# A change to a kernel

A Trainium2 kernel in Tile for eight cores. Each change is traced through the code before it is run; then its result is given, and at the end why.

## The inputs

From the reference program:

~~~python
D_MODEL = 2048
BATCH = 1
SEQ = 256
DEPTH = 1
PLE_DIM = 256
GDN_HEADS = 8
GDN_DK = 128
GDN_DV = 128
GDN_CONV = 4
GDN_CHUNK = 64
MOBA_HEADS = 8
MOBA_DH = 128
MOBA_BLOCK = 256
MOBA_TOPK = 3
MOBA_Q_BLOCK = 64
D_FF = -(-8 * D_MODEL // (3 * 256)) * 256
RMS_EPS = 1e-6
GDN_QK_W = GDN_HEADS * GDN_DK
GDN_V_W = GDN_HEADS * GDN_DV
MOBA_W = MOBA_HEADS * MOBA_DH
MIX_W = GDN_V_W + MOBA_W
IN_SPLITS = (GDN_QK_W, GDN_QK_W, GDN_V_W, GDN_V_W, GDN_HEADS, GDN_HEADS, MOBA_W, MOBA_W, MOBA_W)
IN_W = sum(IN_SPLITS)
CONV_W = 2 * GDN_QK_W + GDN_V_W
kernel_name = "hybrid_gdn_moba_parallel_heads"
_drawn_inputs = setup_float32
def setup_float32(seed: int = 0) -> dict:
    key = jax.random.key(0)
    ks = jax.random.split(key, 20)
    f32 = jnp.float32
    nrm = lambda k, shape, s: jax.random.normal(k, shape, f32) * s
    gain = lambda k, shape: 1.0 + 0.02 * jax.random.normal(k, shape, f32)
    dt = jnp.exp(jax.random.uniform(ks[6], (DEPTH, GDN_HEADS), f32, np.log(1e-3), np.log(1e-1)))
    return {
        "x": jax.random.normal(ks[0], (BATCH, SEQ, D_MODEL), f32),
        "p": jax.random.normal(ks[1], (DEPTH, BATCH, SEQ, PLE_DIM), f32),
        "attn_norm": gain(ks[2], (DEPTH, D_MODEL)),
        "w_in": nrm(ks[3], (DEPTH, D_MODEL, IN_W), D_MODEL ** -0.5),
        "conv_w": nrm(ks[4], (DEPTH, CONV_W, GDN_CONV), GDN_CONV ** -0.5),
        "A_log": jnp.log(jax.random.uniform(ks[5], (DEPTH, GDN_HEADS), f32, 1.0, 16.0)),
        "dt_bias": dt + jnp.log(-jnp.expm1(-dt)),
        "gdn_norm": gain(ks[7], (DEPTH, GDN_DV)),
        "q_norm": gain(ks[8], (DEPTH, MOBA_DH)),
        "k_norm": gain(ks[9], (DEPTH, MOBA_DH)),
        "w_o": nrm(ks[10], (DEPTH, MIX_W, D_MODEL), MIX_W ** -0.5),
        "ffn_norm": gain(ks[11], (DEPTH, D_MODEL)),
        "w_gate": nrm(ks[12], (DEPTH, D_MODEL, D_FF), D_MODEL ** -0.5),
        "w_up": nrm(ks[13], (DEPTH, D_MODEL, D_FF), D_MODEL ** -0.5),
        "w_down": nrm(ks[14], (DEPTH, D_FF, D_MODEL), D_FF ** -0.5),
        "ple_norm": gain(ks[15], (DEPTH, D_MODEL)),
        "w_ple_gate": nrm(ks[16], (DEPTH, D_MODEL, D_MODEL), D_MODEL ** -0.5),
        "w_ple_proj": nrm(ks[17], (DEPTH, PLE_DIM, D_MODEL), PLE_DIM ** -0.5),
    }
def setup_float32(seed=0):
    import zlib
    import numpy as np
    out = dict(_drawn_inputs(seed))
    spreads = {}
    factors = {'attn_norm': 4.014,
     'gdn_norm': 7.059,
     'q_norm': 8.0,
     'k_norm': 8.0,
     'ffn_norm': 12.793,
     'ple_norm': 200.0,
     'p': 8.0,
     'w_ple_gate': 8.0,
     'w_ple_proj': 8.0}
    for name, (base, spread) in spreads.items():
        noise = np.random.default_rng([zlib.crc32(name.encode()), seed]).standard_normal(out[name].shape)
        drawn = base * np.exp(spread * noise) if base else spread * noise
        out[name] = __import__('jax').numpy.asarray(drawn.astype(out[name].dtype))
    for name, factor in factors.items():
        out[name] = (out[name] * factor).astype(out[name].dtype)
    return out
def setup_inputs():
    return {k: jnp.asarray(v).astype(jnp.bfloat16) for k, v in setup_float32(0).items()}
~~~

## The kernel

This version passes the check below. Parts that the changes do not touch are left out, as marked.

~~~python
from concourse import mybir, bass
from concourse.libnrt import PhysicalAddress
from concourse.replica_groups import get_dma_mask_from_physical, logical_to_physical_core_id
BF = mybir.dt.bfloat16
F16 = mybir.dt.float16
F32 = mybir.dt.float32
ACTF = mybir.ActivationFunctionType
ALU = mybir.AluOpType
AX = mybir.AxisListType
E8 = ("core_a", "core_b", "hbm")
GRP = [list(range(8))]
NEG = -1.0e30
def input_shard_spec():
    return {
        "A_log": (None, E8),
        "dt_bias": (None, E8),
        "w_o": (None, None, E8),
        "w_gate": (None, None, E8),
        "w_up": (None, None, E8),
        "w_down": (None, E8, None),
        "w_ple_gate": (None, None, E8),
        "w_ple_proj": (None, None, E8),
        "ffn_norm": (None, E8),
    }
PACE = 6
ORDER = """
# ... lines 27 to 47 left out
BANKS = """
# ... lines 49 to 51 left out
ALT = """
# ... lines 53 to 58 left out
NWARM = 3
NW0 = 2
WG_ = (5, 7)
AG_ = (6,)
def kernel(tc, ins, outs):
# ... lines 64 to 66 left out
        def __init__(self, key, eng):
            self.key, self.eng = key, eng
        def __getattr__(self, m):
            def f(*a, **k):
                ops.append((self.key, getattr(self.eng, m), a, k))
            return f
    V, S, P, T = Rec("V", nc.vector), Rec("S", nc.scalar), Rec("P", nc.gpsimd), Rec("T", nc.tensor)
# ... lines 74 to 78 left out
    with tc.sbuf_pool(name="sb", bufs=1) as sb:
# ... lines 80 to 83 left out
        banks = [ps1.tile([128, 512], F32, name=f"bank{i}") for i in range(8)]
        nbank = []
        bank_of = [int(w) for w in BANKS.split()]
        def bank(tag, n=512, dt=F32):
            nbank.append(tag)
            t = banks[bank_of[len(nbank) - 1]]
            return t[:, 0:n] if dt == F32 else t[:].bitcast(dt)[:, 0:n]
        def v3(ap, a):
            return ap.rearrange("p (a b) -> p a b", a=a)
        def dma(o, i):
            return nc.sync.dma_start(out=o, in_=i)
        xt = [sa.tile([128, 2048], BF, name=f"x{h}") for h in range(2)]
        arow = sa.tile([16, 128], BF, name="arow")
        w16 = sa.tile([128, 16, 16], BF, name="w16")
        alog = sa.tile([128, 2], BF, name="alog")
        convw = sa.tile([128, 3, 4], BF, name="convw")
        def load_in(name, base, parts=1):
            t = sa.tile([128, 16, 128], BF, name=name)
            n = 16 // parts
            for q in range(parts):
                dma(t[:, q * n:(q + 1) * n, :], win[q * n * 128:(q + 1) * n * 128, bass.ds(pid * 128 + base, 128)].rearrange("(k p) c -> p k c", p=128))
            return t
# ... lines 106 to 120 left out
        qkg = sb.tile([128, 2], BF, name="qkg")
        gdn_n = sb.tile([128, 1], BF, name="gdn_n")
        fnorm = sb.tile([128, 2], BF, name="fnorm")
        prow = sb.tile([16, 128], BF, name="prow")
        xown = sb.tile([128, 2, 256], BF, name="xown")
# ... lines 126 to 136 left out
        SYNC = mybir.DependencyInfo(mybir.DependencyClass.Sync, mybir.DependencyReason.DATA)
        def wdma(o, i, gates=()):
            d = nc.sync.dma_start(out=o, in_=i)
            for g in gates:
                tc.add_manual_dep(d.ins, g.name, SYNC, reason="let the exchange go first")
            if len(pace) >= PACE:
                tc.add_manual_dep(d.ins, pace[-PACE].ins.name, SYNC, reason="pace the weight stream")
            pace.append(d)
        w_o = sb.tile([128, 16, 256], BF, name="w_o")
        for q in range(2):
            wdma(w_o[:, q * 8:(q + 1) * 8, :], ins["w_o"][0][q * 1024:(q + 1) * 1024, :].rearrange("(k p) c -> p k c", p=128))
        wpp = sb.tile([128, 2, 256], BF, name="wpp")
        pt = sb.tile([128, 2, 256], BF, name="pt")
        CH = 352
        wg = [sb.tile([128, 16, CH], BF, name=f"wg{c}") for c in range(2)]
        wu = [sb.tile([128, 16, CH], BF, name=f"wu{c}") for c in range(2)]
        def ffn_load(c, a, b, gates=()):
            if c == 2:
                wdma(wpp[:], ins["w_ple_proj"][0].rearrange("(k p) c -> p k c", p=128), gates)
                wdma(pt[:], ins["p"][0, 0].rearrange("(h p) c -> p h c", p=128), gates)
                return
            n = (2, 4)[c]
            for i in range(a, b):
                kh = i // 2
                nm, t = (("w_gate", wg[c]), ("w_up", wu[c]))[i % 2]
                wdma(t[:, kh * n:(kh + 1) * n, :], ins[nm][0][kh * n * 128:(kh + 1) * n * 128, c * CH:(c + 1) * CH].rearrange("(k p) c -> p k c", p=128), gates if i - a < PACE else ())
        ffn_load(0, 0, 2)
        behind = {"o0": [(0, 2, 4)], "o1": [(0, 4, 5)], "h0": [(0, 5, 8)], "h1": [(0, 8, 16), (2, 0, 0), (1, 0, 8)]}
        ENG = mybir.EngineType
        def tile(shape, dt, name):
            return sa.tile(shape, dt, name=name)
        zb = tile([128, 512], BF, "zb")
        V.memset(zb[:], 0.0)
        mh = sb.tile([128, 16], F32, name="mh")
        V.memset(mh[:], -0.5)
        spd = sb.tile([128, 1], F32, name="spd")
        S.activation(out=spd[:], in_=mh[:, 0:1], func=ACTF.Softplus)
        ones32 = sb.tile([128, 128], F32, name="ones32")
# ... lines 175 to 185 left out
        idb = sb.tile([128, 128], BF, name="idb")
        id32 = sb.tile([128, 128], F32, name="id32")
        triu = tile([128, 128], F16, "triu")
        id16 = sb.tile([128, 128], F16, name="id16")
        id16x = sb.tile([128, 128], F16, name="id16x")
# ... lines 191 to 194 left out
        def sel(o, i, cmp, fill, step, cm, base=0, pat=None):
            P.affine_select(out=o, in_=i, pattern=pat or [[step, 128]], compare_op=cmp, fill=fill, base=base, channel_multiplier=cm)
        sel(idb[:], oneb[:], ALU.is_equal, 0.0, -1, 1)
        def warm(n):
            wm = bank("tp")
            for _ in range(n):
                T.matmul(wm, lhsT=zb[:, 0:128], rhs=zb[:], start=True, stop=True)
# ... lines 202 to 205 left out
        V.tensor_scalar(out=id16x[:], in0=idb[:], scalar1=16.0, scalar2=None, op0=ALU.mult)
        def f32of(t, n, name):
            o = sb.tile([128, n], F32, name=name)
            V.tensor_copy(o[:], t)
            return o
        def powm(o, i, n):
            P.tensor_tensor(out=o, in0=i, in1=mh[:, 0:n], op=ALU.pow)
        def rsq(o, ssq, n, inv, eps, name):
            t = sb.tile([128, n], F32, name=name)
            V.tensor_scalar(out=t[:], in0=ssq, scalar1=inv, scalar2=eps, op0=ALU.mult, op1=ALU.add)
            powm(o, t[:], n)
        def ts(eng, o, i, s1, s2=None, op0=ALU.mult, op1=ALU.mult):
            if s2 is None:
                eng.tensor_scalar(out=o, in0=i, scalar1=s1, scalar2=None, op0=op0)
                if recording and eng is V and op0 == ALU.mult:
                    alt[len(ops) - 1] = ("S", nc.scalar.activation, (), dict(out=o, in_=i, func=ACTF.Copy, scale=s1))
            else:
                eng.tensor_scalar(out=o, in0=i, scalar1=s1, scalar2=s2, op0=op0, op1=op1)
        def cp(eng, o, i):
            if eng is S:
                S.copy(out=o, in_=i)
            else:
                eng.tensor_copy(o, i)
            if recording:
                alt[len(ops) - 1] = ("V", nc.vector.tensor_copy, (o, i), {}) if eng is S else ("S", nc.scalar.copy, (), dict(out=o, in_=i))
        nscr = []
        def ssum(eng, o, i):
            nscr.append(tile([128, 128], BF, f"scr{len(nscr)}"))
            if eng is V:
                V.scalar_tensor_tensor(out=nscr[-1][:], in0=i, scalar=1.0, in1=i, op0=ALU.mult, op1=ALU.mult, accum_out=o)
            else:
                S.activation(out=nscr[-1][:], in_=i, func=ACTF.Square, accum_out=o)
        def mm(o, a, b, extra=None):
            T.matmul(o, lhsT=a, rhs=b, start=True, stop=extra is None)
            if extra is not None:
                T.matmul(o, lhsT=id16[:], rhs=extra, start=False, stop=True)
        E_ = (V, S)
# ... lines 243 to 256 left out
        def dgs(ci):
            for i in range(4 * ci, 4 * ci + 4):
                P.tensor_scalar(out=dg[:, i, :], in0=idb[:], scalar1=cwf[:, i:i + 1], scalar2=None, op0=ALU.mult)
# ... lines 260 to 262 left out
        alf = sb.tile([128, 2], F32, name="alf")
        P.tensor_copy(alf[:], alog[:])
        bap = bank("pj", 4)
        def ba_mm(h, a, b):
            for k in range(a, b):
                T.matmul(bap[:, 2 * h:2 * h + 2], lhsT=xnT[:, k, h * 128:(h + 1) * 128], rhs=wba[:, k, :], start=k == 0, stop=k == 15)
# ... lines 269 to 286 left out
        V.tensor_tensor(out=ssx[:], in0=ssp[:, 0, :], in1=ssp[:, 1, :], op=ALU.add)
# ... lines 288 to 304 left out
        def sc_(eng, o, i, s1):
            S.activation(out=o, in_=i, func=ACTF.Copy, scale=s1)
            alt[len(ops) - 1] = ("V", nc.vector.tensor_scalar, (), dict(out=o, in0=i, scalar1=s1, scalar2=None, op0=ALU.mult))
        bc2 = lambda m: m.unsqueeze(1).to_broadcast([128, 2, 128])
        H = (slice(0, 128), slice(128, 256))
        def pch(w, both=False, h=0):
            pj = bank("pj", 256 if both else 128)
            for k in range(16):
                T.matmul(pj, lhsT=w[:, k, :], rhs=xnT[:, k, :] if both else xnT[:, k, H[h]], start=k == 0, stop=k == 15)
            return pj
        def ptok(w, h):
            pj = bank("pj", 128)
            for k in range(16):
                T.matmul(pj, lhsT=xnT[:, k, H[h]], rhs=w[:, k, :], start=k == 0, stop=k == 15)
            return pj
# ... lines 320 to 328 left out
        sel(lo[:], none16[:], ALU.is_gt, 0.0, -1, 1)
        P.tensor_tensor(out=mOff[:], in0=lo[:], in1=mP[:, 0, :], op=ALU.subtract)
        dgs(2)
        evx = tile([128, 2], F32, "evx")
# ... lines 333 to 363 left out
        for i, (op, sg) in enumerate(((ALU.max, -1.0), (ALU.min, 1.0))):
            for h in range(2):
                ts(V, d12[:, i, h, :], gBp[:, h, :], gc[:, h:h + 1], 0.0, op0=ALU.subtract, op1=op)
            S.activation(out=E12[:, i], in_=d12[:, i], func=ACTF.Exp, scale=sg)
        eB = tile([128, 128], F16, "eB")
# ... lines 369 to 376 left out
        V.tensor_tensor(out=dPP[:, :, 1, :], in0=E12[:, 1], in1=bc2(mP[:, 1, :]), op=ALU.mult)
        V.tensor_tensor(out=dPP[:, :, 0, :], in0=E12[:, 0], in1=bc2(mP[:, 0, :]), op=ALU.mult)
# ... lines 379 to 381 left out
        def conv_tok(w, nm, ci):
            pj = pch(w, both=True)
            V.tensor_tensor(out=raws[nm][:, 3:259], in0=pj, in1=rB[:], op=ALU.mult)
            cv = v3(bank("ch", 256), 2)
            for h in range(2):
                for j in range(4):
                    T.matmul(cv[:, h, :], lhsT=raws[nm][:, h * 128 + j:h * 128 + j + 128], rhs=dg[:, ci * 4 + j, :], start=j == 0, stop=j == 3)
            th = tile([128, 2, 128], F32, f"th{nm}")
            S.activation(out=th[:], in_=cv, func=ACTF.Tanh, scale=0.5)
            s2 = tile([128, 2, 128], F16, f"s2{nm}")
            V.scalar_tensor_tensor(out=s2[:], in0=th[:], scalar=1.0, in1=cv, op0=ALU.add, op1=ALU.mult)
            return s2
# ... lines 394 to 426 left out
        def mm_add(h, o, ps, a, b):
            if h == 0:
                mm(ps, a, b)
                V.tensor_tensor(out=o, in0=ps, in1=b, op=ALU.add)
            else:
                mm(ps, a, b, b)
                cp(S, o, ps)
        for h in range(2):
            e = E_[h]
            G = v3(bank("ch", 256), 2)
            mm(G[:, 0, :], kT[:, h, 1, :], kT[:, h, 0, :])
            mm(G[:, 1, :], kT[:, h, 0, :], kT[:, h, 1, :])
            PP = tile([128, 2, 128], F16, f"P1_{h}")
            V.tensor_tensor(out=PP[:], in0=G, in1=dPP[:, h], op=ALU.mult)
            MO = tile([128, 128], F16, f"MO_{h}")
            V.tensor_tensor(out=MO[:], in0=G[:, 0, :], in1=dM[:, h, :], op=ALU.mult)
            Y = tile([128, 128], F16, f"Y1_{h}")
            P.tensor_tensor(out=Y[:], in0=PP[:, 1, :], in1=id16[:], op=ALU.add)
            for lev in range(3):
# ... lines 446 to 455 left out
                PP, Y = P2, Y2
# ... lines 457 to 460 left out
            N = tile([128, 2, 128], F16, f"N1_{h}")
# ... lines 462 to 464 left out
            X = tile([128, nb], F16, f"X0_{h}")
            cp(e, X[:], px)
            for lev in range(3):
# ... lines 468 to 478 left out
                N, X = N2, X2
# ... lines 480 to 500 left out
        gnh = sb.tile([128, 1], F32, name="gnh")
        ts(P, gnh[:], gnf[:], 0.5)
        ones16b = sb.tile([128, 1], BF, name="onesb")
        V.memset(ones16b[:], 1.0)
        def tok_ssq(src, name):
            s_ = tile([128, 128], BF, f"tsq{name}")
            S.activation(out=s_[:], in_=src, func=ACTF.Square)
            p = bank("ch", 1)
            T.matmul(p, lhsT=s_[:], rhs=ones16b[:], start=True, stop=True)
            return p
# ... lines 511 to 533 left out
        osend = [sb.tile([128, 2, 128], F16, name=f"osend{h}") for h in range(2)]
        og = [sb.tile([128, 8, 2, 128], F16, name=f"og{h}") for h in range(2)]
# ... lines 536 to 558 left out
        SC = 128 ** -0.5
# ... lines 560 to 571 left out
        V.scalar_tensor_tensor(out=vm[:], in0=ssm[:], scalar=1.0 / 128, in1=evx[:], op0=ALU.mult, op1=ALU.add)
# ... lines 573 to 579 left out
        for h in range(2):
# ... lines 581 to 595 left out
            mx = tile([128, 1], F32, f"mx{h}")
            V.reduce_max(out=mx[:], in_=scp[:, 0:nk], axis=AX.X)
            nm = tile([128, 1], F32, f"nm{h}")
            ts(V, nm[:], mx[:], rqs[:], -1.0)
            pr = tile([128, 256], F32, f"pr{h}")
            sm = tile([128, 1], F32, f"smx{h}")
            S.activation(out=pr[:, 0:nk], in_=scp[:, 0:nk], func=ACTF.Exp, bias=nm[:], scale=rqs[:], accum_out=sm[:])
            rs = tile([128, 1], F32, f"rs{h}")
            V.reciprocal(rs[:], sm[:])
            pn = tile([128, 256], F16, f"pn{h}")
            ts(V, pn[:, 0:nk], pr[:, 0:nk], rs[:])
            tpp = v3(bank("ch", nk, F16), h + 1)
            for kk in range(h + 1):
                T.transpose(tpp[:, kk, :], pn[:, kk * 128:(kk + 1) * 128], id16[:])
            pT = tile([128, 2, 128], F16, f"pT{h}")
            cp(S, pT[:, 0:h + 1, :], tpp)
            pv = ptok(w_mv, h)
            if h == 0:
                ts(V, mv[:, 0, :], pv, rx[:, 0:1])
            else:
                sc_(S, mv[:, 1, :], pv, rx[:, 1:2])
            po = bank("ch", 128)
            for kk in range(h + 1):
                T.matmul(po, lhsT=mv[:, kk, :], rhs=pT[:, kk, :], start=kk == 0, stop=kk == h)
            cp(E_[h], osend[h][:, 1, :], po)
        def xchg(dst, src, stream, a2a, small=False):
            with tc.collective(replica_groups=GRP, shared_outs=[dst], sems=1, stream=stream) as cc:
                (recv,) = cc.sems
                if a2a:
                    inc = cc.remote_dma_broadcast_einops(dst, src, remote_sem=recv, rearrange="R p S f -> S p R f")
                else:
                    inc = cc.remote_dma_broadcast_einops(dst, src, remote_sem=recv, repeat="R p f -> S p R f")
                cc.wait_inc(recv, inc, acquire=[dst])
        def exchange(dst, src, stream, a2a=False, small=False):
            if emitted:
                xchg(dst, src, stream, a2a)
            else:
                ops.append(("X", xchg, (dst, src, stream, a2a, small), {}))
                wr[len(ops) - 1] = [i for i in range(len(ops) - 1) if ops[i][0] != "X" and out_of(ops[i]) == src.tensor.name]
        def out_of(o):
            w = o[3]["out"] if "out" in o[3] else o[2][0]
            return w.tensor.name
        wr = {}
        emitted = []
        def tile2(shape, dt, name):
            return sb.tile(shape, dt, name=name)
        bk = bank
        for h in range(2):
            exchange(og[h][:].rearrange("p r t c -> p r (t c)"), osend[h][:].rearrange("p t c -> p (t c)"), f"o{h}")
        fnf = tile2([128, 2], F32, "fnf")
        ts(V, fnf[:], fnorm[:], 1.0 / 16)
        pnf = tile2([128, 2], F32, "pnf")
        ts(V, pnf[:], fnorm[:], 1.0 / 1024)
        ptT = tile2([128, 2, 2, 128], BF, "ptT")
        pp05 = tile2([128, 2, 256], F16, "pp05")
        h1 = tile2([128, 2, 2, 128], F32, "h1")
        hss = [tile2([128, 2], F16, f"hss{h}") for h in range(2)]
        hsg = [tile2([128, 8, 2], F16, f"hsg{h}") for h in range(2)]
        hs_ = [tile2([128, 256], F16, f"hsend{h}") for h in range(2)]
        hg = [tile2([128, 8, 256], F16, f"hg{h}") for h in range(2)]
        sqt = [tile2([128, 2, 128], BF, f"sqt{h}") for h in range(2)]
        def ssq_out(psrc, dst, q):
            for j in range(2):
                S.activation(out=q[:, j, :], in_=psrc(j), func=ACTF.Square)
            pss = bk("pd", 1)
            for j in range(2):
                T.matmul(pss, lhsT=q[:, j, :], rhs=ones16b[:], start=j == 0, stop=j == 1)
            hl = dst.bitcast(BF)
            V.tensor_copy(hl[:, 0:1], pss)
            V.tensor_tensor(out=hl[:, 1:2], in0=pss, in1=hl[:, 0:1], op=ALU.subtract)
        def rnorm(src, scale, name):
            ss = tile2([128, 1], F32, f"nss{name}")
            V.reduce_sum(out=ss[:], in_=src.bitcast(BF), axis=AX.XY)
            t = tile2([128, 1], F32, f"nrt{name}")
            ts(V, t[:], ss[:], 1.0 / 2048, 1e-6, op1=ALU.add)
            r = tile2([128, 1], F32, f"nr{name}")
            powm(r[:], t[:], 1)
            rs = tile2([128, 2], F32, f"nrs{name}")
            ts(V, rs[:, 0:1], r[:], 0.5 * scale)
            ts(V, rs[:, 1:2], r[:], r[:], 0.5 * scale * scale / 16.0)
            return rs
        pgu = {}
        def gu(c, h, k0, k1):
            if k0 == 0:
                pgu[c, h] = (bk("pg", CH), bk("pu", CH))
            pg, pu = pgu[c, h]
            for k in range(k0, k1):
                lhs = hg[h][:, k // 2, (k % 2) * 128:(k % 2 + 1) * 128]
                T.matmul(pg, lhsT=lhs, rhs=wg[c][:, k, :], start=k == 0, stop=k == 15)
                T.matmul(pu, lhsT=lhs, rhs=wu[c][:, k, :], start=k == 0, stop=k == 15)
        rf = []
        for h in range(2):
            for j in range(2):
                pw = bank("ch", 128)
                for t in range(2):
                    for r in range(8):
                        T.matmul(pw, lhsT=w_o[:, t * 8 + r, j * 128:(j + 1) * 128], rhs=og[h][:, r, t, :], start=t == 0 and r == 0, stop=False)
                T.matmul(pw, lhsT=xown[:, h, j * 128:(j + 1) * 128], rhs=idb[:], start=False, stop=True)
                if j == 0:
                    sc_(S, hs_[h][:, 0:128], pw, fnf[:, 0:1])
                    cp(V, h1[:, h, 0, :], pw)
                else:
                    ts(V, hs_[h][:, 128:256], pw, fnf[:, 1:2])
                    cp(S, h1[:, h, 1, :], pw)
            exchange(hg[h][:], hs_[h][:], f"h{h}")
            ssq_out(lambda j: h1[:, h, j, :], hss[h][:], sqt[h])
            exchange(hsg[h][:], hss[h][:], f"o{h}", small=True)
            rf.append(rnorm(hsg[h][:], 16.0, f"f{h}"))
        for h in range(2):
            gu(0, h, 0, 16)
        order = [int(w) for w in ORDER.split()]
        for w in ALT.split():
            ops[int(w)] = alt[int(w)]
        ENGS = {ENG.PE, ENG.Activation, ENG.DVE}
        ms2_cm = tc.manual_schedule(engines=ENGS | {ENG.Pool})
        ms2_cm.__enter__()
        done = {}
        for i in order:
            key, f, a, k = ops[i]
            if key == "X" and not emitted:
                emitted.append(True)
                ms2_cm.__exit__(None, None, None)
                ms2_cm = tc.manual_schedule(engines=ENGS | {ENG.SP})
                ms2_cm.__enter__()
            done[i] = f(*a, **k)
            if key == "X" and not a[4]:
                for piece in behind[a[2]]:
                    ffn_load(*piece, gates=[done[j].ins for j in wr[i]])
        recording.clear()
        V, S, P, T = nc.vector, nc.scalar, nc.gpsimd, nc.tensor
        E_ = (V, S)
        sa_cm.__exit__(None, None, None)
        sc_cm = tc.sbuf_pool(name="sc", bufs=1, reuse_waits="tile")
        sc = sc_cm.__enter__()
        wd = [sc.tile([128, 3, 2048], BF, name=f"wd{c}") for c in range(2)]
        wpg = sc.tile([128, 16, 256], BF, name="wpg")
        def tile2(shape, dt, name):
            return sc.tile(shape, dt, name=name)
        turn = {}
        def bk(tag, n=512, dt=F32):
            i = turn[tag] = turn.get(tag, -1) + 1
            t = banks[{"pg": (0, 2), "pu": (1, 3), "tp": (4, 5), "pd": (6, 7)}[tag][i % 2]]
            return t[:, 0:n] if dt == F32 else t[:].bitcast(dt)[:, 0:n]
        def warm2(n):
            if n:
                wm = bk("tp")
                for _ in range(n):
                    T.matmul(wm, lhsT=w_o[:, 0, 0:128], rhs=w_o[:, 0:2, :].rearrange("p a b -> p (a b)"), start=True, stop=True)
        actT = [tile2([128, 6, 128], F16, f"actT{h}") for h in range(2)]
        acs = {}
        def act(c, h):
            pg, pu = pgu[c, h]
            tg = tile2([128, CH], F32, f"tg{h}{c}")
            S.activation(out=tg[:], in_=pg, func=ACTF.Tanh, scale=rf[h][:, 0:1])
            a1 = tile2([128, CH], F32, f"a1{h}{c}")
            V.scalar_tensor_tensor(out=a1[:], in0=tg[:], scalar=1.0, in1=pg, op0=ALU.add, op1=ALU.mult)
            ac = tile2([128, CH], F16, f"ac{h}{c}")
            V.scalar_tensor_tensor(out=ac[:], in0=a1[:], scalar=rf[h][:, 1:2], in1=pu, op0=ALU.mult, op1=ALU.mult)
            acs[c, h] = ac
        def actr(c, h):
            ac = acs[c, h]
            tp = v3(bk("tp", 384, F16), 3)
            for i, n in enumerate((128, 128, 96)):
                T.transpose(tp[0:n, i, :], ac[:, i * 128:i * 128 + n], id16[:])
            V.tensor_copy(actT[h][:, c * 3:c * 3 + 2, :], tp[:, 0:2, :])
            S.copy(out=actT[h][0:96, c * 3 + 2, :], in_=tp[0:96, 2, :])
        for c in range(2):
            for q in range(2):
                wdma(wd[c][:, q, :], ins["w_down"][0][c * CH + q * 128:c * CH + (q + 1) * 128, :])
            wdma(wd[c][0:96, 2, :], ins["w_down"][0][c * CH + 256:c * CH + 352, :])
        for q in range(2):
            wdma(wpg[:, q * 8:(q + 1) * 8, :], ins["w_ple_gate"][0][q * 1024:(q + 1) * 1024, :].rearrange("(k p) c -> p k c", p=128))
        act(0, 0)
        act(0, 1)
        tpps = []
        for h in range(2):
            tpps.append(v3(bk("tp", 256, BF), 2))
            for k in range(2):
                T.transpose(tpps[h][:, k, :], pt[:, h, k * 128:(k + 1) * 128], idb[:])
            V.tensor_copy(ptT[:, h], tpps[h])
        gu(1, 0, 0, 3)
        actr(0, 0)
        tpn = bk("tp", 16, BF)
        T.transpose(tpn, prow[:], idb[0:16, 0:16])
        pn16 = tile2([128, 16], F32, "pn16")
        ts(V, pn16[:], tpn, 1.0 / 64)
        for h in range(2):
            ppj = bk("pd", 256)
            for k in range(2):
                T.matmul(ppj, lhsT=ptT[:, h, k, :], rhs=wpp[:, k, :], start=k == 0, stop=k == 1)
            S.activation(out=pp05[:, h, :], in_=ppj, func=ACTF.Copy, scale=1.0 / 32)
        gu(1, 0, 3, 9)
        actr(0, 1)
        gu(1, 0, 9, 16)
        act(1, 0)
        gu(1, 1, 0, 7)
        actr(1, 0)
        gu(1, 1, 7, 16)
        act(1, 1)
        part0 = tile2([128, 8, 256], F16, "part0")
        recv0 = tile2([128, 8, 256], F16, "recv0")
        part1 = [tile2([128, 8, 128], F16, f"part1{j}") for j in range(2)]
        recv1 = [tile2([128, 8, 128], F16, f"recv1{j}") for j in range(2)]
        wpn = tile2([128, 16, 256], F16, "wpn")
        hg20 = tile2([128, 8, 256], F16, "hgb0")
        hg21 = [tile2([128, 8, 128], F16, f"hgb1{j}") for j in range(2)]
        hs2s = [tile2([128, 1], F32, f"hsbs{h}") for h in range(2)]
        hg2s = [tile2([128, 8, 1], F32, f"hgbs{h}") for h in range(2)]
        h2p = [tile2([128, 256], F32, f"h2p{h}") for h in range(2)]
        h2t = [tile2([128, 2, 128], F16, f"h2_{h}") for h in range(2)]
        sqk = [tile2([128, 2, 128], BF, f"sqk{h}") for h in range(2)]
        fin = [tile2([128, 8, 256], BF, f"fin{h}") for h in range(2)]
        h1s = tile2([128, 2, 2, 128], F32, "h1s")
        P.tensor_scalar(out=h1s[:], in0=h1[:], scalar1=1.0 / 16, scalar2=None, op0=ALU.mult)
        h2b = [None, None]
        def scale_w(ks):
            for k in ks:
                ts(V, wpn[:, k, :], wpg[:, k, :], pn16[:, k:k + 1])
        def down0(q):
            pd = bk("pd", 512)
            for i in range(6):
                n = 96 if i % 3 == 2 else 128
                T.matmul(pd, lhsT=actT[0][0:n, i, :], rhs=wd[i // 3][0:n, i % 3, q * 512:(q + 1) * 512], start=i == 0, stop=i == 5)
            cp(V if q % 2 == 0 else S, part0[:, 2 * q:2 * q + 2, :].rearrange("p a b -> p (a b)"), pd)
        def down1(j, s0, ns, e, tag, mid=None):
            pd = bk(tag, ns * 128)
            for i in range(6):
                if i == 4 and mid:
                    mid()
                n = 96 if i % 3 == 2 else 128
                w = wd[i // 3][0:n, i % 3, :].rearrange("p (s j c) -> p j s c", s=8, j=2)[:, j, s0:s0 + ns, :]
                T.matmul(v3(pd, ns), lhsT=actT[1][0:n, i, :], rhs=w, start=i == 0, stop=i == 5)
            cp(e, part1[j][:, s0:s0 + ns, :], v3(pd, ns))
        def h2res(h, j, ph):
            V.scalar_tensor_tensor(out=h2t[h][:, j, :], in0=ph, scalar=1.0 / 16, in1=h1s[:, h, j, :], op0=ALU.mult, op1=ALU.add)
        def h2tok(h, js=(0, 1, 2)):
            for j in js:
                if j == 2:
                    continue
                if j == 0:
                    h2b[h] = bk("pg", 256)
                T.matmul(h2b[h][:, j * 128:(j + 1) * 128], lhsT=h2t[h][:, j, :], rhs=id16x[:], start=True, stop=True)
            if 2 in js:
                V.scalar_tensor_tensor(out=h2p[h][:], in0=pp05[:, h, :], scalar=16.0, in1=h2b[h], op0=ALU.mult, op1=ALU.add)
        def ssq_sq(h, js=(0, 1)):
            for j in js:
                S.activation(out=sqk[h][:, j, :], in_=h2t[h][:, j, :], func=ACTF.Square, scale=16.0)
        def ssq_mm(h):
            pss = bk("tp", 1)
            for j in range(2):
                T.matmul(pss, lhsT=sqk[h][:, j, :], rhs=ones16b[:], start=j == 0, stop=j == 1)
            return pss
        def ssq_x(h, pss):
            V.tensor_copy(hs2s[h][:], pss)
            exchange(hg2s[h][:], hs2s[h][:], f"gs{h}")
        def rn(h):
            ss = tile2([128, 1], F32, f"nssp{h}")
            V.reduce_sum(out=ss[:], in_=hg2s[h][:], axis=AX.XY)
            t = tile2([128, 1], F32, f"nrtp{h}")
            ts(V, t[:], ss[:], 2.0 ** -29, 1e-6 * 2.0 ** -18, op1=ALU.add)
            r = tile2([128, 1], F32, f"nrp{h}")
            powm(r[:], t[:], 1)
            return r
        def out_half(h, pg, rp):
            tg = tile2([128, 256], F16, f"tgp{h}")
            S.activation(out=tg[:], in_=pg, func=ACTF.Tanh, scale=rp[:, 0:1])
            m = tile2([128, 256], F16, f"mp{h}")
            V.tensor_tensor(out=m[:], in0=tg[:], in1=pp05[:, h, :], op=ALU.mult)
            ob = tile2([128, 256], BF, f"ob{h}")
            V.scalar_tensor_tensor(out=ob[:], in0=m[:], scalar=16.0, in1=h2p[h][:], op0=ALU.mult, op1=ALU.add)
            return ob
        def out_send(h, ob):
            with tc.collective(replica_groups=GRP, shared_outs=[fin[h][:]], sems=1, stream=f"f{h}") as cc:
                (recv,) = cc.sems
                for arm in tc.SwitchCoreId([mybir.EngineType.Pool]):
                    me = arm.logical % 8
                    phys = [logical_to_physical_core_id(arm.logical - me + r, arm.node_id_4) for r in range(8)]
                    to = PhysicalAddress.from_phys(phys[0], node_id=arm.node_id_4)
                    cc.remote_dma(fin[h][:, me, :], ob[:], remote_sem=recv, pid=to.pnc, routing_id=to.rid,
                                  dma_engine_mask=get_dma_mask_from_physical(phys[me], phys[0]))
                    if me == 0:
                        inc = sum(get_dma_mask_from_physical(p, phys[0]).bit_count() for p in phys)
                        cc.wait_inc(recv, inc, acquire=[fin[h][:]])
        def h2sum1(j):
            ph = bk("pg" if j == 0 else "pu", 128)
            for r in range(8):
                T.matmul(ph, lhsT=recv1[j][:, r, :], rhs=id16x[:], start=r == 0, stop=r == 7)
            h2res(1, j, ph)
            exchange(hg21[j][:], h2t[1][:, j, :], f"g1{j}")
        down0(0)
        scale_w(range(0, 3))
        down0(1)
        actr(1, 1)
        scale_w(range(3, 8))
        down0(2)
        scale_w(range(8, 16))
        down0(3)
        exchange(recv0[:], part0[:], "d0", a2a=True)
        down1(0, 0, 4, V, "pd")
        down1(0, 4, 4, S, "pd")
        exchange(recv1[0][:], part1[0][:], "d10", a2a=True)
        s4 = tile2([128, 4, 256], F16, "s4")
        V.tensor_tensor(out=s4[:], in0=recv0[:, 0:4, :], in1=recv0[:, 4:8, :], op=ALU.add)
        s2_ = tile2([128, 2, 256], F16, "s2_")
        V.tensor_tensor(out=s2_[:], in0=s4[:, 0:2, :], in1=s4[:, 2:4, :], op=ALU.add)
        s1_ = tile2([128, 256], F16, "s1_")
        V.tensor_tensor(out=s1_[:], in0=s2_[:, 0, :], in1=s2_[:, 1, :], op=ALU.add)
        ph0 = [bk("pg", 128), bk("pu", 128)]
        down1(1, 0, 4, S, "pd", mid=lambda: [T.matmul(ph0[j], lhsT=s1_[:, j * 128:(j + 1) * 128], rhs=id16x[:], start=True, stop=True) for j in range(2)])
        for j in range(2):
            h2res(0, j, ph0[j])
        exchange(hg20[:], h2t[0][:].rearrange("p a b -> p (a b)"), "g0")
        ssq_sq(0)
        down1(1, 4, 2, V, "pd")
        down1(1, 6, 2, S, "tp")
        exchange(recv1[1][:], part1[1][:], "d11", a2a=True)
        h2sum1(0)
        pss = ssq_mm(0)
        ssq_sq(1, (0,))
        ssq_x(0, pss)
        h2tok(0)
        pgp = [bk("pd", 256), bk("pd", 256)]
        def ple0(a, b):
            for k in range(a, b):
                T.matmul(pgp[0], lhsT=hg20[:, k // 2, (k % 2) * 128:(k % 2 + 1) * 128], rhs=wpn[:, k, :], start=k == 0, stop=k == 15)
        def ple1(j):
            for r in range(8):
                T.matmul(pgp[1], lhsT=hg21[j][:, r, :], rhs=wpn[:, 2 * r + j, :], start=j == 0 and r == 0, stop=j == 1 and r == 7)
        ple0(0, 9)
        h2tok(1, (0,))
        h2sum1(1)
        ssq_sq(1, (1,))
        rp0 = rn(0)
        ple0(9, 15)
        h2tok(1, (1,))
        pss = ssq_mm(1)
        ssq_x(1, pss)
        h2tok(1, (2,))
        ple0(15, 16)
        ple1(0)
        ple1(1)
        ob0 = out_half(0, pgp[0], rp0)
        rp1 = rn(1)
        out_send(0, ob0)
        ob1 = out_half(1, pgp[1], rp1)
        out_send(1, ob1)
        with tc.If(pid == 0):
            for h in range(2):
                nc.sync.dma_start(out=out[0, h * 128:h * 128 + 128, :], in_=fin[h][:].rearrange("p r c -> p (r c)"))
        ms2_cm.__exit__(None, None, None)
        sc_cm.__exit__(None, None, None)
        ps1_cm.__exit__(None, None, None)
~~~

## The check

Each version is built for the chip and then run in the instruction-level simulator with its race detector on. The run must end, and the outputs must be finite and agree with the reference within bounds. A version can fail by a data race, a semaphore race, a deadlock, NaN or inf, wrong values, a read of memory that it has not written, or a refusal by the build. The simulator fills memory that was never written with NaN and refuses most reads of bytes that still belong to an earlier tile. Tile gives a tile its slot at its first write; tiles of one tag take their slots in the order in which the code first writes them, while other ready work may be reordered; a deadlock over slots is found when the kernel is built.

## Change 1, to the kernel above

~~~diff
--- before.py
+++ after.py
@@ -799,8 +799,8 @@
         wpn = tile2([128, 16, 256], F16, "wpn")
         hg20 = tile2([128, 8, 256], F16, "hgb0")
         hg21 = [tile2([128, 8, 128], F16, f"hgb1{j}") for j in range(2)]
-        hs2s = [tile2([128, 1], F32, f"hsbs{h}") for h in range(2)]
-        hg2s = [tile2([128, 8, 1], F32, f"hgbs{h}") for h in range(2)]
+        hs2s = [tile2([128, 2], F16, f"hsbs{h}") for h in range(2)]
+        hg2s = [tile2([128, 8, 2], F16, f"hgbs{h}") for h in range(2)]
         h2p = [tile2([128, 256], F32, f"h2p{h}") for h in range(2)]
         h2t = [tile2([128, 2, 128], F16, f"h2_{h}") for h in range(2)]
         sqk = [tile2([128, 2, 128], BF, f"sqk{h}") for h in range(2)]
@@ -846,11 +846,13 @@
                 T.matmul(pss, lhsT=sqk[h][:, j, :], rhs=ones16b[:], start=j == 0, stop=j == 1)
             return pss
         def ssq_x(h, pss):
-            V.tensor_copy(hs2s[h][:], pss)
+            hl = hs2s[h][:].bitcast(BF)
+            V.tensor_copy(hl[:, 0:1], pss)
+            V.tensor_tensor(out=hl[:, 1:2], in0=pss, in1=hl[:, 0:1], op=ALU.subtract)
             exchange(hg2s[h][:], hs2s[h][:], f"gs{h}")
         def rn(h):
             ss = tile2([128, 1], F32, f"nssp{h}")
-            V.reduce_sum(out=ss[:], in_=hg2s[h][:], axis=AX.XY)
+            V.reduce_sum(out=ss[:], in_=hg2s[h][:].bitcast(BF), axis=AX.XY)
             t = tile2([128, 1], F32, f"nrtp{h}")
             ts(V, t[:], ss[:], 2.0 ** -29, 1e-6 * 2.0 ** -18, op1=ALU.add)
             r = tile2([128, 1], F32, f"nrp{h}")
~~~

### Trace

1. The diff, hunk by hunk.
 - Hunk 1: `hs2s[h]` goes from [128, 1] F32 to [128, 2] F16, and `hg2s[h]` from [128, 8, 1] F32 to [128, 8, 2] F16. Both come from pool `sc`, under the same names.
 - Hunk 2: in `ssq_x`, one `V.tensor_copy` becomes a BF copy into `hl[:, 0:1]` and a subtract of PSUM minus that copy into `hl[:, 1:2]`. The exchange on stream `gs{h}` keeps its operands.
 - Hunk 3: `rn` reduces `hg2s[h][:].bitcast(BF)` into F32 `ss`.

2. Sizes. `hs2s` is 1 × 4 = 4 bytes per partition before and 2 × 2 = 4 after. `hg2s` is 8 × 4 = 32 before and 8 × 2 × 2 = 32 after. Pool space and remote bytes are unchanged.

3. Does the exchange still fit its einops pattern? `exchange(hg2s[h][:], hs2s[h][:], f"gs{h}")` finds `emitted` non-empty, so it calls `xchg` with `a2a` False and `repeat="R p f -> S p R f"`. The source has f = 2 and the destination 8 × 2. The earlier small exchange has exactly this form: `hss[h]` [128, 2] F16 into `hsg[h]` [128, 8, 2] F16. Each partition row stays 4 bytes, and `inc` comes from the call and feeds `cc.wait_inc(recv, inc, acquire=[dst])`, so no semaphore constant has to follow the dtype.

4. Who writes the bytes before the send? `hl` is a 2-byte-to-2-byte view, so `hl[:, 0:1]` is bytes 0–1 and `hl[:, 1:2]` is bytes 2–3. Together they cover the row the exchange reads. The exchange reads through F16 while the writes go through BF of the same tile. Does the tracker tie the two views? `ssq_out` does the same with `dst.bitcast(BF)` of an F16 tile, and dependencies follow the tile's accesses, with Tile generating the semaphores. The send therefore follows both writes.

5. The added subtract reads `hl[:, 0:1]`, which the preceding Vector instruction wrote. The Trainium skill's page on VectorE warns that its DRAIN does not make a same-engine read-after-write safe and that a semaphore is needed. Here the tile access history gives the RAW edge, and no `tile_critical` wraps it. `manual_schedule` fixes order for the listed engines; the printed lines do not show it removing waits, and the hazard stays with Tile to cover.

6. Operand legality. `in0=pss` is one PSUM tensor input and `in1` is SBUF, so the limit of one PSUM tensor input holds. The output is BF in SBUF, so the PSUM four-byte write rule is not involved. Both SBUF operands start at partition 0.

7. PSUM lifetime. `pss = bk("tp", 1)` takes bank 4 or 5. Now two Vector reads use it rather than one. For h = 0, `ssq_x(0, pss)` follows `ssq_sq(1, (0,))`, which reads SBUF on ScalarE. The next `tp` use is `ssq_mm(1)` in the other bank by the `i % 2` turn. No later `tp` allocation after `ssq_mm(1)` is printed, so the longer read delays nothing into a conflict, and a same-bank access by another engine would be serialized by Tile's bank tracker.

8. Precision. For v = sum of squares, hi = bf16(v) and lo = bf16(v − hi). |v − hi| is at most about 2^-8 of v and lo rounds it by at most 2^-8 again, leaving at most about 2^-16 relative error. `rn` sums 8 × 2 = 16 BF values in F32: each core's hi and lo, in either order. The total is the same sum the F32 path formed. The scale `2.0 ** -29` needs no change, since the sum is of the same quantity.

9. Could reinterpreting matter? The tiles are only named F16; no printed instruction computes on them as F16. If bits of BF values look like F16 NaN or inf (BF exponents with bits 14–10 all set mean about 2^121 and up as BF), the sums would have to be that large. `sqk` is the square of 16·h2t, and h2t is F16, so each square is at most 2^40 and 256 of them sum to at most 2^48. As BF, exponent 175 is 10101111b, whose top five bits are not all ones. A small negative lo is far lower in exponent. A DMA of equal dtypes copies bytes, so a NaN check on F16 views would not fire either.

10. The reduce. `axis=AX.XY` on a [128, 8, 2] view reduces both free dims to [128, 1]; `rnorm` has the identical form with `src.bitcast(BF)`. The output `ss` is F32, so no low-precision accumulation is raised. The bitcast keeps the last dim at 2, as both dtypes are two bytes. All 16 elements arrive: eight senders, two elements each, behind the acquire.

11. Weighing. The riskiest new access is the subtract's read of `hl[:, 0:1]` right behind its writer on the same engine; Tile's RAW tracking on `hs2s[h]` closes it. Space, counts, legality and precision all close too. The forecast is a pass, with the remaining doubt on the left-out scheduling lines.

Verdict before the run: it passes the check (chance of passing: 95 in 100).

### Result

The version passed the check.

## Why change 1 passed

A near version produced NaN or inf:

~~~text
concourse.bass_interp.WorkerFailure: Worker process crashed during simulation: 2 (exit code 1), 3 (exit code 1), 4 (exit code 1), 5 (exit code 1), 6 (exit code 1), 7 (exit code 1), 8 (exit code 1)
Worker 2 raised bass_rust.NonfiniteError: hsbs0_1329 has 4 nan elements, 1.5625%
(The other workers' errors are in this exception's `raised`, and on stderr.)
~~~

From that version to this one:

~~~diff
--- before.py
+++ after.py
@@ -847,9 +847,11 @@
             return pss
         def ssq_x(h, pss):
-            V.tensor_copy(hs2s[h][:].bitcast(F32), pss)
+            hl = hs2s[h][:].bitcast(BF)
+            V.tensor_copy(hl[:, 0:1], pss)
+            V.tensor_tensor(out=hl[:, 1:2], in0=pss, in1=hl[:, 0:1], op=ALU.subtract)
             exchange(hg2s[h][:], hs2s[h][:], f"gs{h}")
         def rn(h):
             ss = tile2([128, 1], F32, f"nssp{h}")
-            V.reduce_sum(out=ss[:], in_=hg2s[h][:].rearrange("p r c -> p (r c)").bitcast(F32), axis=AX.X)
+            V.reduce_sum(out=ss[:], in_=hg2s[h][:].bitcast(BF), axis=AX.XY)
             t = tile2([128, 1], F32, f"nrtp{h}")
             ts(V, t[:], ss[:], 2.0 ** -29, 1e-6 * 2.0 ** -18, op1=ALU.add)
~~~

The place most likely to break is the declared type of the exchanged tiles. `hs2s[h]` and `hg2s[h]` are now F16, while their bytes hold something else.

The near version put the F32 sum there through `hs2s[h][:].bitcast(F32)`. Its run stopped with "hsbs0_1329 has 4 nan elements, 1.5625%". A [128, 2] tile has 256 elements, and 4/256 is 1.5625 %, so the simulator counted NaN in the declared F16 view. The low half of an F32 is mantissa bits, and any pattern can appear there: about one in 32 has F16's five exponent bits all set, or about 4 of 128. The message names no instruction; likely it was the exchange's read of the tile.

The passing version writes two BF halves: `V.tensor_copy(hl[:, 0:1], pss)` and the subtract into `hl[:, 1:2]`. A BF half looks like F16 NaN or inf only when the top five of its eight exponent bits are ones, a magnitude of at least 2^121. The sum covers 256 squares of 16·`h2t`, with `h2t` F16, so it is at most 2^48, and the remainder is smaller still.

`reduce_sum` over `.bitcast(BF)` adds the halves again in F32. The deciding rule, a finiteness check in the dtype of the view being read (F16 here, since the exchange reads `hs2s[h][:]` without a bitcast), is read from the message's percentage, which fits 256 two-byte elements; the message names no dtype. Behaviour on the chip: not run.

The trace in hindsight. The forecast was right. Step 9 decided it: its bound (2^48, exponent 175 = 10101111b, against 2^121) is the reason the F16 view stays finite.

In the same step the conclusion "so a NaN check on F16 views would not fire either" holds for this version, but the reason given for it, that a DMA of equal dtypes copies bytes, does not carry it: the near version's exchange had the same equal dtypes, and its `hsbs0_1329` was flagged with 4 of 256 elements NaN by just such a check. Only the exponent bound closes the point.

Step 11 ranked the subtract's read of `hl[:, 0:1]` as riskiest, missing that the dtype view was the live risk. Step 5 rested partly on unseen builder behaviour of `manual_schedule`; the pass settles that doubt for the simulator only.

To carry over. When a tile's declared dtype differs from the values stored in it by bitcast, check that every stored bit pattern is finite in the dtype of each view through which it is read, which is the declared dtype where the read takes no bitcast: split BF halves of bounded size pass as F16, while the low half of an F32 can read as NaN.
